# A change to a kernel

A Trainium2 kernel in Tile. Each change is traced through the code before it is run; then its result is given, and at the end why.

## The inputs

From the reference program:

~~~python
D_MODEL = 1024
BATCH = 1
SEQ = 512
DEPTH = 2
N_META = 16
MIX_WIDTH = D_MODEL
FOX_WIDTH = MIX_WIDTH // 2
RET_WIDTH = MIX_WIDTH - FOX_WIDTH
FOX_HEAD_DIM = 64
FOX_HEADS = FOX_WIDTH // FOX_HEAD_DIM
RET_HEADS = 4
RET_HEAD_DIM = RET_WIDTH // RET_HEADS
D_FF = -(-8 * D_MODEL // (3 * 256)) * 256
BLOCK_Q = 128
RET_CHUNK = 128
ROPE_BASE = 10000.0
EPS = 1e-6
FGATE_BIAS_MEAN = 3.0
RET_LOG_GAMMA = tuple(math.log(1.0 - 2.0 ** (-5 - h)) for h in range(RET_HEADS))
IN_SIZES = (FOX_WIDTH, FOX_WIDTH, FOX_WIDTH, FOX_HEADS, RET_WIDTH, RET_WIDTH, RET_WIDTH, RET_WIDTH)
IN_COLS = sum(IN_SIZES)
SPLIT_POINTS = tuple(int(v) for v in np.cumsum(IN_SIZES)[:-1])
kernel_name = "hymba_fox_retnet_hybrid"
_drawn_inputs = setup_inputs
def setup_inputs(seed: int = 0) -> dict:
    key = jax.random.key(seed)
    ks = jax.random.split(key, 12)
    f32 = jnp.float32
    x = jax.random.normal(ks[0], (BATCH, SEQ, D_MODEL), f32)
    meta_tokens = jax.random.normal(ks[1], (N_META, D_MODEL), f32)
    attn_norm = 1.0 + 0.02 * jax.random.normal(ks[2], (DEPTH, D_MODEL), f32)
    w_in = jax.random.normal(ks[3], (DEPTH, D_MODEL, IN_COLS), f32) * D_MODEL ** -0.5
    b_fgate = FGATE_BIAS_MEAN + 0.5 * jax.random.normal(ks[4], (DEPTH, FOX_HEADS), f32)
    ret_gn = 1.0 + 0.02 * jax.random.normal(ks[5], (DEPTH, RET_WIDTH), f32)
    w_out = jax.random.normal(ks[6], (DEPTH, MIX_WIDTH, D_MODEL), f32) * MIX_WIDTH ** -0.5
    ffn_norm = 1.0 + 0.02 * jax.random.normal(ks[7], (DEPTH, D_MODEL), f32)
    w_gate = jax.random.normal(ks[8], (DEPTH, D_MODEL, D_FF), f32) * D_MODEL ** -0.5
    w_up = jax.random.normal(ks[9], (DEPTH, D_MODEL, D_FF), f32) * D_MODEL ** -0.5
    w_down = jax.random.normal(ks[10], (DEPTH, D_FF, D_MODEL), f32) * D_FF ** -0.5
    final_norm = 1.0 + 0.02 * jax.random.normal(ks[11], (D_MODEL,), f32)
    return {"x": x, "meta_tokens": meta_tokens, "attn_norm": attn_norm, "w_in": w_in,
            "b_fgate": b_fgate, "ret_gn": ret_gn, "w_out": w_out, "ffn_norm": ffn_norm,
            "w_gate": w_gate, "w_up": w_up, "w_down": w_down, "final_norm": final_norm}
def setup_inputs(seed=0):
    import zlib
    import numpy as np
    out = dict(_drawn_inputs(seed))
    spreads = {}
    factors = {'ret_gn': 4.224, 'ffn_norm': 2.727, 'final_norm': 2.824}
    for name, (base, spread) in spreads.items():
        noise = np.random.default_rng([zlib.crc32(name.encode()), seed]).standard_normal(out[name].shape)
        drawn = base * np.exp(spread * noise) if base else spread * noise
        out[name] = __import__('jax').numpy.asarray(drawn.astype(out[name].dtype))
    for name, factor in factors.items():
        out[name] = (out[name] * factor).astype(out[name].dtype)
    return out
~~~

## The kernel

This version passes the check below. Parts that the changes do not touch are left out, as marked.

~~~python
import math
from contextlib import ExitStack
import numpy as np
import concourse.bass as bass
import concourse.tile as tile
from concourse import mybir
from concourse._compat import with_exitstack
F32 = mybir.dt.float32
F32R = mybir.dt.float32r
AF = mybir.ActivationFunctionType
ALU = mybir.AluOpType
D = 1024
NK = D // 128
SEQ = 512
META = 16
T = SEQ + META
DEPTH = 2
FH = 8
FP = FH // 2
RH = 4
DFF = 2816
NF = DFF // 128
ROUNDS = ((0, 2), (2, 6), (6, 10), (10, 14), (14, 18), (18, 22))
PLAIN = 2
SEVENTHS = (1, 2, 3, 4)
SEVEN = (0, 1, 2, 3)
HB = NK // 2
EPS = 1e-6
NBLK = SEQ // 128
TP = 128 * (NBLK + 1)
GAMMA = tuple(1.0 - 2.0 ** (-5 - h) for h in range(RH))
# ... lines 32 to 37 stand in the diff
    const = ctx.enter_context(tc.tile_pool(name="const", bufs=1))
# ... lines 39 to 46 stand in the diff
    pick = const.tile([32 + FH, FH], F32, name="pick")
    vec = const.tile([128, vecs.shape[1]], F32, name="vec")
    nc.scalar.dma_start(vec, vecs)
# ... lines 50 to 52 left out
    wide = tmp.tile([128, T], F32R, name="wide", tag="sg", bufs=1)[:, 0:512]
    nc.vector.memset(wide.bitcast(F32), 1.0)
    epsc = const.tile([128, 1], F32, name="epsc")
    nc.vector.memset(epsc, EPS)
    onec = const.tile([128, 1], F32, name="onec")
# ... lines 58 to 64 stand in the diff
            old, cm = phase.pop(side)
            cm.__exit__(None, None, None)
            phase.pop(old)
        if name:
            cm = tc.tile_pool(name=name, bufs=1, side=side, reuse_waits="tile")
            phase[side] = name, cm
            phase[name] = cm.__enter__()
    def enter_att(l):
# ... lines 73 to 77 left out
        for s in range(2):
            rest = slice(64 * (1 - s), 64 * (2 - s))
# ... lines 80 to 111 left out
    def sv(t, real, p0=0, p1=128):
        if real:
            return t[p0:p1, META:T]
        return t[p0:p1, 0:T].rearrange("p (a b) -> p a b", a=2)
    def pv(ps, real, p0=0, p1=128):
        if real:
            return ps[p0:p1, 0, 0:SEQ]
        return ps[p0:p1, :, 0:HALF]
# ... lines 120 to 125 left out
    def split(hi, lo, src, pinned=False):
        return [pin(f, pinned).ins for f in (nc.scalar.copy(hi, src), nc.vector.tensor_sub(lo, src, hi.bitcast(F32)))]
    jobs = []
    later = set()
    def fetch(j):
        job = jobs[j]
        if "load" in job:
            job["load"]()
        elif "raw" not in job:
            n = job["src"].shape[1]
            job["raw"] = wp.tile([128, NK, 128], F32, name="raw", tag="raw", bufs=4)
# ... lines 137 to 145 stand in the diff
        job = jobs[j]
        fetch(j)
# ... lines 148 to 161 stand in the diff
            c0 = job["split"]
            c1 = min(n, c0 + (2 if j < 2 and c0 < 4 else 4))
            size, hi, lo = job["w"][c0 // job["w"][0][0]]
            o = c0 % size
            hi, lo = hi[:, o:o + c1 - c0], lo[:, o:o + c1 - c0]
            marks, after, before = job["after"] or (None, None, None)
            with tc.high_priority() if j == 5 else tc.issue_after(marks[after]) if after else ExitStack():
# ... lines 169 to 174 left out
    def dense_steps(src, parts, pool=False, banks=False, ahead=(1, 4), own=None, wait=None, far=False, after=None):
        j = len(jobs)
        jobs.append({"src": src, "pool": pool, "own": own, "after": after})
        def chunk(k0, k, n, xs, cols, ps, done):
            def go():
# ... lines 180 to 184 left out
                size = jobs[j]["w"][0][0]
                _, hi, lo = jobs[j]["w"][(k0 + k) // size]
                wk = (k0 + k) % size
                xh, xl = xs(k)
                for i, (w, x) in enumerate(((hi, xh), (hi, xl), (lo, xh))):
                    for b, (c0, c1) in enumerate(cols):
                        nc.tensor.matmul(ps[1][b][:, 0:c1 - c0], w[:, wk, :], x[:, c0:c1],
                                         start=(k == 0 and i == 0), stop=(k == n - 1 and i == 2))
                if k == n - 1:
                    done(ps[0]) if wait is None else wait.append((ps[0], done))
                for half, at_step in enumerate(ahead):
                    if k0 + k == at_step:
# ... lines 197 to 202 stand in the diff
            ps = []
            steps += [chunk(k0, k, n, xs, cols, ps, done) for k in range(n)]
        return steps
    def run(steps):
        for f in steps:
            f()
    def late(f):
        later.add(f)
        return f
    def spread(steps, a, b):
        d = (b - a) / max(len(steps) - 1, 1)
        return [(a + (i + (0.8 if f in later else 0)) * d, f) for i, f in enumerate(steps)]
    def merge(base, *placed):
        todo = sorted((p for group in placed for p in group), key=lambda p: p[0])
        out = []
        for i, f in enumerate(base):
            while todo and todo[0][0] <= i:
# ... lines 220 to 229 stand in the diff
    def tt(name, dt=F32):
        tag, bufs = tags[name]
        return tmp.tile([128, T], dt, name=name, tag=tag, bufs=bufs)
    def at(tag, dt=F32R, shape=(128, T), bufs=None):
        return phase["att"].tile(list(shape), dt, name=tag, tag=tag, bufs=bufs)
    def fft(tag, dt=F32R, shape=(128, T), bufs=None):
        return phase["ffn"].tile(list(shape), dt, name=tag, tag=tag, bufs=bufs)
    def col_parts(src, cols, pinned=False):
# ... lines 238 to 247 left out
    def col_rstd(parts, n, cols, rname, pinned=False, aside=False, mark=None):
# ... lines 249 to 272 left out
    FULL = ((0, HALF), (HALF, T))
    REAL = ((META, T),)
# ... lines 275 to 278 left out
    def scale_split(st, gcol, cols, then=None):
# ... lines 280 to 293 left out
    def squares(st, cols, pinned=False, att=True):
# ... lines 295 to 313 left out
    def rstd(st, cols, rname="R", pinned=False):
# ... lines 315 to 317 left out
    V_ATTN, V_FFN, V_FIN, V_GN = 0, 2 * NK, 4 * NK, 5 * NK
    ROWS = ((0, 64), (64, 128))
# ... lines 320 to 322 left out
    def gate_weights(l, st, pinned=False):
# ... lines 324 to 344 left out
        for ps, (c0, c1) in zip(psf, FULL):
# ... lines 346 to 377 left out
    def fox_dense(l, g, ly, real, st):
        QC = REAL if real else FULL
        first = l + g == 0
# ... lines 381 to 426 left out
        return [dense_steps(w_in[l, 3 * g + i], [(0, lambda k: ly["x"][k], NK, c, f)], g > 0 or (i == 2 and not first), i == 2,
                            ((), (6, 6))[i] if first and i < 2 else (1, 4), own if first and i == 2 else None, ly["wait"] if first and i < 2 else None)
# ... lines 429 to 451 left out
            pt = take(pm_tiles, "pm") if b < 0 else p_tiles[0][:, PSTEP * b:PSTEP * b + nk]
# ... lines 453 to 532 left out
                    nc.tensor.transpose(rb[:, 128 * b:128 * b + 128], st["rows"][:, 128 * b:128 * b + 128], idt)
# ... lines 534 to 537 left out
        steps = []
# ... lines 539 to 553 left out
    KOFF = (0, 128, 256, 384, SEQ)
    KLEN = (128, 128, 128, 128, META)
    def ret_dense(l, hd, ly, real, st, which, other):
        QC = REAL if real else FULL
        def rope_done(nm, rl):
            def go(ps):
                xsw = tt("xsw")
                nc.scalar.copy(sv(xsw, rl, 0, 64), pv(ps, rl, 64, 128))
                nc.scalar.copy(sv(xsw, rl, 64, 128), pv(ps, rl, 0, 64))
                nc.vector.tensor_mul(sv(xsw, rl), sv(xsw, rl), sv(ly["sr"], rl))
                t1 = tt("tq")
                nc.vector.tensor_mul(sv(t1, rl), pv(ps, rl), sv(ly["cr"], rl))
                nc.vector.tensor_add(sv(t1, rl), sv(t1, rl), sv(xsw, rl))
                th = at(nm + "h")
                tl = at(nm + "l")
                split(sv(th, rl), sv(tl, rl), sv(t1, rl))
                st[nm] = (th, tl)
# ... lines 571 to 592 left out
        job = {"q": (0, QC, rope_done("rq", real)), "k": (1, FULL, rope_done("rk", False)),
               "v": (2, FULL, v_done), "g": (3, QC, g_done)}
# ... lines 595 to 597 left out
        QC = REAL if real else FULL
        qlo = META if real else 0
        kept = {}
# ... lines 601 to 692 left out
                            st["rest"] = nc.vector.tensor_sub(sv(sl, real), sv(sq, real), sv(sh, real).bitcast(F32)).ins
# ... lines 694 to 719 left out
    def add_h(m, real, after=None):
        def go(ps):
            if isinstance(ps, list):
                for t, (c0, c1) in zip(ps, REAL if real else FULL):
                    nc.vector.tensor_add(h[m][:, c0:c1], t[:, 0:c1 - c0], h[m][:, c0:c1])
            else:
                with tc.high_priority():
                    add = nc.vector.tensor_add(sv(h[m], real), pv(ps, real), sv(h[m], real))
                if after is not None:
                    after["added", m] = add.ins
        return go
    def out_proj(l, rnd, mix, real, after=None):
        cols = REAL if real else FULL
        xs = lambda k: mix[k]["mix"]
# ... lines 734 to 736 left out
        return sum([dense_steps(w_out[l, rnd, m2], [(4 * s, xs, 4, cols, add_h(2 * m2 + s, real, after[0] if after else None)) for s in range(2)],
                                rnd == 0 or m2 < 3, rnd == 1 and m2 == 1, () if rnd == 1 and m2 == 3 else (1, 4),
                                spent(m2) if rnd == 1 and 0 < m2 < 3 else None, far=rnd == 1 and m2 == 1, after=after[m2] if after and m2 else None) for m2 in range(NK // 2)], [])
    def ffn(l, st, real, last):
        QC = REAL if real else FULL
        t0 = META if real else 0
        w = (T - t0) // 2
        HC = ((t0, t0 + w), (t0 + w, T))
# ... lines 745 to 751 stand in the diff
        def act_tile(f):
            return fft(f"ah{f % 8}"), fft(f"al{f % 8}")
        def g_done(f):
            def go(ps):
                sg = tt("sg")
                if isinstance(ps, list):
                    for v, (c0, c1) in zip(ps, QC):
                        nc.vector.scalar_tensor_tensor(sg[:, c0:c1], v[:, 0:c1 - c0], RSC, st["R"][:, c0:c1],
                                                       ALU.mult, ALU.mult)
                else:
                    nc.vector.scalar_tensor_tensor(sv(sg, real), pv(ps, real), RSC, sv(st["R"], real), ALU.mult, ALU.mult)
                silu(sv(sg, real))
                sgs[f] = sg
            return go
        def u_done(f):
            def go(ps):
                u = tt("tq")
                with tc.high_priority() if f == PLAIN - 1 else ExitStack():
                    nc.vector.scalar_tensor_tensor(sv(u, real), pv(ps, real), RSC, sv(st["R"], real), ALU.mult, ALU.mult)
                nc.vector.tensor_mul(sv(u, real), sv(u, real), sv(sgs[f], real))
                fh, fl = act_tile(f)
                split(sv(fh, real), sv(fl, real), sv(u, real))
                acts[f] = (fh, fl)
            return go
        def x_forms(k):
            def go():
# ... lines 778 to 782 left out
                g0, g1 = vcol(V_FFN + l * NK + k), vcol(V_FFN + l * NK + HB + k)
# ... lines 784 to 786 left out
                for i, t in enumerate((sc[:, 1], s[:, 0])):
                    nc.vector.scalar_tensor_tensor(s[:, 1 + i], b[1], g1, t, ALU.mult, ALU.subtract)
                nc.vector.scalar_tensor_tensor(s[:, 3], a[1], g1, s[:, 2], ALU.mult, ALU.subtract)
                th, tl = (t[:, k % 2] for t in st["t"][k // 2])
                split(th, tl, s)
            return go
        def t_form(i):
            return lambda k: [t[:, k % 2, i] for t in st["t"][k // 2]]
# ... lines 795 to 817 stand in the diff
                        nc.tensor.matmul(bank()[:, 0:b.shape[-1]], a[:, o + k, :], b, start=(fresh and k == 0 and i == 0),
# ... lines 819 to 824 stand in the diff
            return [i for i in SEVENTHS if ROUNDS[i][0] <= f < ROUNDS[i][1]]
        def token_forms(f, u2):
            r = seventh(f)[0]
            f0 = ROUNDS[r][0]
            k = (f - f0) % 2
            first = [two(t)[:, 1] for t in acts[f0 + k]]
            if f - f0 < 2:
# ... lines 832 to 837 left out
            second, third = ([fft(f"f{n}{k}{p}", shape=(128, w)) for p in "hl"] if odd(r) else
# ... lines 839 to 849 left out
        def fourth_form(r, k):
            if k == 0:
                forms[r] = [tt("sqh", F32R), tt("sql", F32R)]
            c, d = (halves[k][:, i] for i in range(2))
            hi, lo = forms[r, 4, k] = [two(t)[:, k] for t in forms[r]]
            nc.vector.tensor_sub(c, c, d)
            split(hi, lo, c)
        def form(r, n):
            return lambda k: forms[r, n, k]
# ... lines 859 to 934 stand in the diff
                if "a" not in self.t:
# ... lines 936 to 944 stand in the diff
                with tc.high_priority() if self.f == PLAIN else ExitStack():
# ... lines 946 to 956 stand in the diff
                splits(hi, lo, a[:, HB:NK])
# ... lines 958 to 967 stand in the diff
            def keep(self, i):
                def go():
                    z, y, x = (self.bank(n)()[:, 0:w] for n in "zyx")
                    with tc.high_priority():
                        if i == 0:
                            nc.scalar.copy(z, x)
                        elif i == 1:
                            self.t["e"] = fft("e", F32, (128, 272), 2)[:, 0:w]
                            nc.scalar.copy(self.t["e"], y)
                        elif i == 2:
                            nc.vector.tensor_add(y, x, self.t["e"])
                        else:
                            nc.vector.tensor_add(self.t["e"], x, self.t["e"])
                return go
# ... lines 982 to 985 left out
                    nc.vector.scalar_tensor_tensor(two(sg), self.t["zy"][:, :, 0:w], RSC, two(st["R"]), ALU.mult, ALU.mult)
# ... lines 987 to 989 left out
            def done(self):
# ... lines 991 to 1000 left out
                if self.f - ROUNDS[seventh(self.f)[0]][0] < 2:
                    split(two(fh)[:, 0], two(fl)[:, 0], u2[:, 0])
                else:
                    split(fh[:, c], fl[:, c], u[:, c])
# ... lines 1005 to 1020 stand in the diff
                if t:
                    return
# ... lines 1023 to 1072 stand in the diff
            units[f + 1] = Unit(f + 1)
            heads[f + 1] = units[f + 1].head()
            return heads[f + 1][0]
        steps = []
        fills = []
        for r, (f0, f1) in enumerate(ROUNDS):
            for f in range(f0, f1):
# ... lines 1080 to 1087 stand in the diff
                    heads = {i: u.head() for i, u in units.items()}
                    steps += [s for i in range(2) for t in heads.values() for s in t[i]]
# ... lines 1090 to 1127 stand in the diff
            na, nb = PA[1] - PA[0], PB[1] - PB[0]
            fin = {}
            adds = []
            def add_part(m, c0, c1, bank):
                def go():
                    adds.append((m, bank()))
                    if c0 == t0 and m == 0:
                        return
                    for i, ps in adds:
                        f = nc.vector.tensor_add(h[i][:, c0:c1], ps[:, 0:c1 - c0], h[i][:, c0:c1])
                        if c0 > t0:
                            pin(f)
                    adds.clear()
                return go
            rnd = []
            for c0, c1 in (PA, PB):
                for m in range(NK):
                    ps = []
                    def bank(ps=ps, m=m, c0=c0):
                        if not ps:
                            if c0 == t0 and m < 2:
                                if "pair" not in fin:
                                    fin["pair"] = psum()
                                ps.append(fin["pair"][:, m])
# ... lines 1152 to 1158 stand in the diff
                nc.scalar.activation(fin["ya"][m // HB][:, m % HB], h[m][:, ca], AF.Copy, scale=gf[:, m:m + 1])
            def scale_b(*ms):
                for m in ms:
                    pin(nc.scalar.activation(fin["yb"][:, m], h[m][:, cb], AF.Copy, scale=gf[:, m:m + 1]))
            def square_b(m):
                if m == 0:
                    t, t2 = (fft("S", F32, (128, 4, w), 2) for _ in range(2))
# ... lines 1166 to 1253 left out
            places = [(end, after_a)] + [(end + n * (i + 1), f) for i, f in enumerate(
                (after_0, after_1, after_2, after_3, after_4, after_5, after_6, after_7))]
            steps += merge(rnd, places)
        for i in range(HB):
            steps.insert(NK + 4 + 7 * i, x_forms(i))
# ... lines 1259 to 1265 stand in the diff
        real = l == DEPTH - 1
        QC = REAL if real else FULL
        ly, ff = {"wait": []}, {}
        fox = [{} for _ in range(FP)]
        ret = [{} for _ in range(RH)]
# ... lines 1271 to 1283 left out
        plan = []
# ... lines 1285 to 1311 left out
        def more_ring(i):
            return lambda: convert(ff["first"][i])
# ... lines 1314 to 1322 left out
        def aside():
            for i, (ps, done) in enumerate(ly["wait"]):
                t = tt("tq")
                pin(nc.scalar.copy(sv(t, False), pv(ps, False)))
                ly["wait"][i] = t, done
            convert(4, NK, True)
        def scaled():
# ... lines 1330 to 1336 stand in the diff
            plan += [lambda: squares(ly, FULL)] + q[:7] + stats + q[7:] + gates + sums + k
        plan += v + [ropes]
        def ret_places(hd, *places):
            f = rs[hd]
            return list(zip(places, (f[0], f[1], f[2], f[4], f[3], f[5], f[6], f[7], f[8], f[9])))
        for g in range(2):
            main, rest = fs[g]
# ... lines 1344 to 1347 left out
        main, rest = fs[2]
# ... lines 1349 to 1351 left out
        main, rest = fs[3]
# ... lines 1353 to 1357 left out
        plan += merge(base, spread(main, 2, 46.5), spread(rest, 51, 56),
                      ret_places(2, 26, 23.5, 24.5, 32, 28, 33.5, 36, 56.5, 40.5, 57.5),
                      ret_places(3, 52, 45.5, 47.5, 57.5, 54.9, 58.5, 60, 64.1, 63, 64.2))
# ... lines 1361 to 1373 stand in the diff
    cos, sin = np.cos(ang), np.sin(ang)
    rope = np.stack([np.concatenate([cos, cos], 0), np.concatenate([-sin, sin], 0)]).astype(np.float32)
# ... lines 1376 to 1383 left out
def kernel(x, meta_tokens, attn_norm, w_in, b_fgate, ret_gn, w_out, ffn_norm, w_gate, w_up, w_down, final_norm):
# ... lines 1385 to 1391 left out
    cols = []
# ... lines 1393 to 1398 left out
    cols = np.concatenate(cols)
# ... lines 1400 to 1405 left out
    order = [0, 4, 1, 5, 2, 6, 3, 7]
# ... lines 1407 to 1412 left out
        "w_gate": tiles(a["w_gate"]),
        "w_up": tiles(a["w_up"]),
# ... lines 1415 to 1424 left out
    for n, v in ins.items():
        v = np.ascontiguousarray(v)
        arrays[n] = v
        args.append(nc.dram_tensor(n, v.shape, mybir.dt.from_np(v.dtype), kind="ExternalInput").ap())
    args.append(nc.dram_tensor("out_t", (NK, 128, SEQ), F32, kind="ExternalOutput").ap())
# ... lines 1430 to 1434 left out
~~~

## The check

Each version is built for the chip and then run in the instruction-level simulator with its race detector on. The run must end, and the outputs must be finite and agree with the reference within bounds. A version can fail by a data race, a semaphore race, a deadlock, NaN or inf, wrong values, a read of memory that it has not written, or a refusal by the build. The simulator fills memory that was never written with NaN and refuses most reads of bytes that still belong to an earlier tile. Tile gives a tile its slot at its first write; tiles of one tag take their slots in the order in which the code first writes them, while other ready work may be reordered; a deadlock over slots is found when the kernel is built.

## Change 1, to the kernel above

~~~diff
--- before.py
+++ after.py
@@ -32,6 +32,8 @@
 NEG = -1.0e30
 HALF = T // 2
 PSTEP = 416
+UP = 0
+LEAD = 14
 @with_exitstack
 def hybrid_kernel(ctx, tc, x_t, w_in, w_fl, w_out, w_gate, w_up, w_down, vecs, b_fg, rope, decay, mask, ident, out_t):
     nc = tc.nc
@@ -39,8 +41,6 @@
     state = ctx.enter_context(tc.tile_pool(name="state", bufs=1))
     wp = ctx.enter_context(tc.tile_pool(name="wp", bufs=2))
     tmp = ctx.enter_context(tc.tile_pool(name="tmp", bufs=2))
-    psd = ctx.enter_context(tc.tile_pool(name="psd", bufs=2, space=bass.MemoryType.PSUM))
-    psa = ctx.enter_context(tc.tile_pool(name="psa", bufs=4, space=bass.MemoryType.PSUM))
     h = [state.tile([128, T], F32, name=f"h{k}") for k in range(NK)]
     idt = const.tile([128, 128], F32, name="idt")
     msk = const.tile([128, T], F32, name="msk")
@@ -58,7 +58,7 @@
     nc.vector.memset(onec, 1.0)
     nc.gpsimd.memset(msk[:, 0:T - 128], 0.0)
     p_tiles, t_tiles, pm_tiles, v_tiles, end_tiles, q_tiles, k_tiles, f_tiles = [], [], [], [], [], [], [], []
-    rot = {"pm": 0}
+    rot = {"pm": 0, "": 0}
     phase = {}
     def enter(name, side="left"):
         if side in phase:
@@ -137,9 +137,12 @@
             if j > 1:
                 nc.sync.dma_start(job["raw"], job["src"]) if n == NK else \
                     nc.sync.dma_start(job["raw"][:, 0:n], job["src"])
-    def wring(tag):
-        pool = phase["ring"] if tag[0] == "f" else wp
-        return pool.tile([128, NK, 128], F32R, name=tag, tag=tag, bufs=3 if tag[0] == "f" else 2)
+    def slot(i):
+        pool, n, size = (phase["ring"], f"f{i - 2}", HB) if i > 1 else (wp, f"{i}", NK)
+        return [pool.tile([128, size, 128], F32R, name=p + n, tag=p + n, bufs=1) for p in ("whi", "wlo")]
+    def wring():
+        rot[""] += 1
+        return slot((rot[""] - 1) % 2)
     def convert(j, upto=NK, pinned=False):
         if j >= len(jobs):
             return
@@ -148,14 +151,14 @@
         if "make" in job:
             if "w" not in job:
                 n = job["n"]
-                hi, lo = (wring(job["ring"] + p) for p in ("whi", "wlo"))
+                hi, lo = job["home"]() if "home" in job else slot(job["slot"])
                 job["w"] = [(NK, hi, lo)]
                 job["make"](hi[:, 0:n], lo[:, 0:n])
             return
         n = job["src"].shape[1]
         if "w" not in job:
             job["w"] = job["own"]() if job["own"] else \
-                [(NK, *[wring(i) for i in ("whi", "wlo")])]
+                [(NK, *wring())]
             job["split"] = 0
         sub = nc.gpsimd.tensor_sub if job["pool"] else nc.vector.tensor_sub
         while job["split"] < min(n, upto):
@@ -197,6 +200,7 @@
                         convert(j + 1, 4 * half + 4)
                         if far:
                             convert(j + 2, 4 * half + 4)
+            go.use = j, 2
             return go
         steps = []
         for k0, xs, n, cols, done in parts:
@@ -220,10 +224,27 @@
                 out.append(todo.pop(0)[1])
             out.append(f)
         return out + [f for _, f in todo]
-    def psum():
-        return psd.tile([128, 2, 512], F32, name="psd", tag="psd")
-    def psum_a():
-        return psa.tile([128, 512], F32, name="psa", tag="psa")
+    def banks(ffn):
+        for cm in reversed(phase.pop("banks", [])):
+            cm.__exit__(None, None, None)
+        if ffn is None:
+            return
+        phase["banks"] = cms = [tc.tile_pool(name=n, bufs=k, space=bass.MemoryType.PSUM, reuse_waits="tile") for n, k in (("psd", 2), ("psa", 4))]
+        for n, cm in zip(("psd", "psa"), cms):
+            phase[n] = cm.__enter__()
+        rot.update(psd=0, psa=0, ffn=ffn)
+    def bank_tile(key, n, i, shape):
+        tag, bufs = key, n
+        if rot["ffn"]:
+            if i is None:
+                rot[key] += 1
+                i = rot[key] - 1
+            tag, bufs = f"{key}{i % n}", 1
+        return phase[key].tile([128, *shape], F32, name=tag, tag=tag, bufs=bufs)
+    def psum(i=None):
+        return bank_tile("psd", 2, i, (2, 512))
+    def psum_a(i=None):
+        return bank_tile("psa", 4, i, (512,))
     tags = {"tq": ("w", 4), "xsw": ("w", 4), "sq": ("w", 4), "sd": ("w", 4), "ol": ("w", 4), "z": ("w", 4),
             "z2": ("w", 4), "sqh": ("sqh", 1), "sql": ("sql", 1), "ge": ("nwt", 1), "r": ("w", 4),
             "sg": ("sg", 1), "R": ("R", 1), "nwt": ("nwt", 1), "ss": ("nwt", 1)}
@@ -745,7 +766,6 @@
         xs = lambda k: st["x"][k]
         sgs, acts = {}, {}
         held = []
-        turns = [len(jobs)]
         halves, forms = {}, {}
         def two(t):
             return t[:, t0:T].rearrange("p (a b) -> p a b", a=2)
@@ -795,23 +815,49 @@
         def x_block(row, col):
             c0, c1 = HC[col]
             return lambda k: [t[:, c0:c1] for t in st["x"][HB * row + k]]
-        def add_job(ring=None, **job):
-            job["ring"] = "f" if ring == "f" or ring is None and turns[0] % 2 else ""
-            turns[0] += ring is None
+        def add_job(**job):
             jobs.append(job)
             return len(jobs) - 1
-        def need(j):
-            for i in range(j, min(j + jobs[j].get("reach", 3), len(jobs))):
-                if i <= j or "make" in jobs[i]:
-                    convert(i)
+        def place_jobs(steps):
+            clock, first, final = [0], {}, {}
+            for n, s in enumerate(steps):
+                j, cost = getattr(s, "use", (None, 0))
+                clock.append(clock[-1] + cost)
+                first.setdefault(j, n)
+                final[j] = n
+            first.pop(None)
+            free = dict.fromkeys(range(5), -1)
+            begin = {}
+            order = sorted(first, key=first.get)
+            units = [j for j in order if jobs[j].get("unit")]
+            for i, j in enumerate(order):
+                if "make" not in jobs[j]:
+                    for s in ((2, 3), (UP,), (), (1 - UP,))[i]:
+                        free[s] = final[j]
+                    continue
+                if "home" in jobs[j]:
+                    begin.setdefault(first[j] - LEAD, []).append(j)
+                    continue
+                some = (UP,) if j in units else (0, 1) if jobs[j]["n"] == NK else [s for s in free if s != UP or first[j] > final[units[-1]]]
+                s = jobs[j]["slot"] = min(some, key=free.get)
+                n = first[j]
+                while n > free[s] + 1 and clock[n] > clock[first[j]] - LEAD:
+                    n -= 1
+                begin.setdefault(n, []).append(j)
+                free[s] = final[j]
+            def both(js, s):
+                def go():
+                    for j in js:
+                        convert(j)
+                    s()
+                return go
+            return [both(begin[n], s) if n in begin else s for n, s in enumerate(steps)]
         def splits(hi, lo, src):
             nc.scalar.copy(hi, src)
             nc.vector.tensor_sub(lo, src, hi.bitcast(F32))
         def product(j, o, x, bank, fresh, final, n=HB, done=None):
             def chunk(k):
                 def go():
-                    if k == 0:
-                        need(j)
                     _, hi, lo = jobs[j]["w"][0]
                     xh, xl = x(k)
                     for i, (a, b) in enumerate(((hi, xh), (hi, xl), (lo, xh))):
@@ -819,6 +865,7 @@
                                          stop=(k == n - 1 and i == 2), skip_group_check=not (fresh and final))
                     if k == n - 1 and done:
                         done()
+                go.use = j, 1
                 return go
             return [chunk(k) for k in range(n)]
         def seventh(f):
@@ -859,76 +906,84 @@
         def act_block(f0, row, col):
             return lambda k: [two(t)[:, col] for t in acts[f0 + 2 * row + k]]
         class Pair:
-            def __init__(self, r, p):
-                self.r, self.p = r, p
+            def __init__(self, r, p, other):
+                self.r, self.p, self.other = r, p, other
                 self.f0, self.f1 = ROUNDS[r]
                 self.t = {}
-                self.w1 = add_job("f", load=self.load, make=self.make1, n=NK)
-            def rest(self):
-                self.w2 = add_job(load=self.load, make=self.make2, n=6)
+                self.j = [add_job(load=self.load, make=m, n=n) for m, n in ((self.make1, 4), (self.make2, 4), (self.make3, 4), (self.make4, 2))]
             def load(self):
                 if "r" not in self.t:
                     t = self.t["r"] = wp.tile([128, NK, 128], F32, name="raw", tag="raw", bufs=4)
                     for i in range(2):
                         nc.sync.dma_start(t[:, HB * i:HB * i + HB], w_down[l, 2 * self.p + i, :, self.f0:self.f1])
             def make1(self, hi, lo):
+                splits(hi, lo, self.t["r"][:, 0:4])
+            def make2(self, hi, lo):
                 r = self.t["r"]
                 s = self.t["s"] = fft("S", F32, (128, HB, 128), 2)
-                splits(hi[:, 0:4], lo[:, 0:4], r[:, 0:4])
                 nc.vector.tensor_add(s[:, 2:4], r[:, 4:6], r[:, 6:8])
                 nc.vector.tensor_sub(s[:, 0:2], s[:, 2:4], r[:, 0:2])
-                splits(hi[:, 4:8], lo[:, 4:8], s)
-            def make2(self, hi, lo):
+                splits(hi, lo, s)
+            def make3(self, hi, lo):
+                r = self.t["r"]
+                nc.vector.tensor_sub(r[:, 4:6], r[:, 0:2], r[:, 4:6])
+                splits(hi, lo, r[:, 4:8])
+            def make4(self, hi, lo):
                 r, s = self.t["r"], self.t["s"]
-                nc.vector.tensor_sub(r[:, 4:6], r[:, 0:2], r[:, 4:6])
-                splits(hi[:, 0:4], lo[:, 0:4], r[:, 4:8])
                 nc.vector.tensor_sub(r[:, 2:4], r[:, 2:4], s[:, 0:2])
-                splits(hi[:, 4:6], lo[:, 4:6], r[:, 2:4])
+                splits(hi, lo, r[:, 2:4])
+            def home(self, n):
+                if n in (1, 6, 5):
+                    return shared()[:, self.p, (1, 6, 5).index(n)]
+                i, col = {2: (0, 0), 3: (0, 1), 4: (1, 0), 7: (1, 1)}[n]
+                return two(h[2 * self.p + i])[:, col]
             def bank(self, n):
                 def go():
                     if n not in self.t:
-                        if n == "x":
-                            self.t["x"] = psum_a()
+                        if n in (6, 5):
+                            ps = self.t["both"] = psum(self.other())
+                            self.t[6], self.t[5] = ps[:, 0], ps[:, 1]
                         else:
-                            ps = self.t["zy"] = psum()
-                            self.t["z"], self.t["y"] = ps[:, 0], ps[:, 1]
+                            self.t[n] = psum_a(spare(n in (2, 4)))
                     return self.t[n]
                 return go
-            def keep(self):
-                z, x = (self.bank(n)()[:, 0:w] for n in "zx")
-                with tc.high_priority():
-                    nc.scalar.copy(z, x)
-            def add(self, i, col, n):
+            def move(self, n, back):
                 def go():
-                    o = two(h[2 * self.p + i])
+                    self.bank(n)()
+                    if n in (6, 5):
+                        o, v = shared()[:, self.p, 1:3], self.t["both"][:, :, 0:w]
+                    else:
+                        o, v = self.home(n), self.t[n][:, 0:w]
                     with tc.high_priority():
-                        if col is None:
-                            nc.vector.tensor_add(o, self.t["zy"][:, :, 0:w], o)
-                        else:
-                            nc.vector.tensor_add(o[:, col], self.t[n][:, 0:w], o[:, col])
+                        nc.scalar.copy(o, v) if back else nc.scalar.copy(v, o)
                 return go
             def steps(self):
-                x, y, z = (self.bank(n) for n in "xyz")
-                r, b = self.r, lambda row, col: act_block(self.f0, row, col)
-                return (product(self.w1, 0, b(0, 0), x, True, False, 2, self.keep),
-                        product(self.w1, 4, form(r, 2), x, False, False, 2, self.add(0, 1, "x")),
-                        product(self.w1, 2, b(1, 0), z, False, True, 2),
-                        product(self.w1, 6, form(r, 1), y, True, False, 2, self.add(1, 1, "y")),
-                        product(self.w2, 0, form(r, 3), x, False, False, 2, self.add(1, 1, "x")),
-                        product(self.w2, 4, b(1, 1), y, False, True, 2, self.add(0, None, "zy")),
-                        product(self.w2, 2, form(r, 4), x, False, True, 2, self.add(1, 0, "x")))
+                b = lambda row, col: act_block(self.f0, row, col)
+                first = self.r == SEVENTHS[0]
+                x = {1: (0, 0, b(0, 0)), 2: (0, 2, b(1, 0)), 6: (1, 0, form(self.r, 2)), 5: (1, 2, form(self.r, 1)),
+                     7: (2, 0, form(self.r, 3)), 4: (2, 2, form(self.r, 4)), 3: (3, 0, b(1, 1))}
+                fresh = lambda n: first and n in (1, 6, 5)
+                return ({n: product(self.j[j], o, t, self.bank(n), fresh(n), True, 2, None if n == 6 else self.move(n, True)) for n, (j, o, t) in x.items()},
+                        {n: [] if fresh(n) else [self.move(n, False)] for n in x})
+            def join(self):
+                g = {n: self.home(n) for n in range(1, 8)}
+                for o, x, y in ((2, 2, 1), (1, 1, 6), (5, 1, 5), (3, 3, 5), (1, 1, 7), (4, 4, 1), (7, 7, 5)):
+                    nc.vector.tensor_add(g[o], g[x], g[y])
+        def shared():
+            if "shared" not in st:
+                st["shared"] = fft("pp", F32, (128, NK // 2, 3, w))
+            return st["shared"]
+        def spare(i):
+            return st["order"][2 + i]
         class Unit:
             def __init__(self, f):
                 self.f = f
                 self.t = {}
-                self.w1 = add_job(load=self.load, make=self.make1, n=NK)
+                self.w1 = [add_job(load=self.load, make=self.make1(i), n=HB) for i in range(2)]
             def second(self):
-                self.w2 = add_job(load=self.load, make=self.make2, n=NK)
+                self.w2 = add_job(load=self.load, make=self.make2, n=NK, unit=True)
             def third(self):
-                self.w3 = add_job(load=self.load, make=self.make3, n=NK)
-            def rest(self):
-                self.second()
-                self.third()
+                self.w3 = [add_job(load=self.load, make=self.make3(i), n=HB) for i in range(2)]
             def last(self):
                 self.w4 = add_job(load=self.load, make=self.make4, n=HB)
             def load(self):
@@ -936,9 +991,11 @@
                     for n, src, pool, tag, bufs in (("a", w_gate, wp, "raw", 4), ("b", w_up, phase["ffn"], "fraw", 2)):
                         self.t[n] = pool.tile([128, NK, 128], F32, name=tag, tag=tag, bufs=bufs)
                         nc.sync.dma_start(self.t[n], src[l, self.f])
-            def make1(self, hi, lo):
-                with tc.issue_after(st["ready"]) if self.f == PLAIN else ExitStack():
-                    splits(hi, lo, self.t["a"])
+            def make1(self, i):
+                def go(hi, lo):
+                    with tc.issue_after(st["ready"]) if self.f == PLAIN else ExitStack():
+                        splits(hi, lo, self.t["a"][:, HB * i:HB * i + HB])
+                return go
             def make2(self, hi, lo):
                 a, b = self.t["a"], self.t["b"]
                 s = self.t["s"] = fft("S", F32, (128, NK, 128), 2)
@@ -946,11 +1003,14 @@
                     nc.vector.tensor_add(s[:, HB:NK], b[:, 0:HB], b[:, HB:NK])
                     nc.vector.tensor_sub(s[:, 0:HB], s[:, HB:NK], a[:, 0:HB])
                     splits(hi, lo, s)
-            def make3(self, hi, lo):
-                a, b = self.t["a"], self.t["b"]
-                with tc.high_priority(60) if self.f == PLAIN else ExitStack():
-                    nc.vector.tensor_sub(b[:, 0:HB], a[:, 0:HB], b[:, 0:HB])
-                    splits(hi, lo, b)
+            def make3(self, i):
+                def go(hi, lo):
+                    a, b = (self.t[n][:, HB * i:HB * i + HB] for n in "ab")
+                    with tc.high_priority(60) if self.f == PLAIN else ExitStack():
+                        if i == 0:
+                            nc.vector.tensor_sub(b, a, b)
+                        splits(hi, lo, b)
+                return go
             def make4(self, hi, lo):
                 a, s = self.t["a"], self.t["s"]
                 nc.vector.tensor_sub(a[:, HB:NK], a[:, HB:NK], s[:, 0:HB])
@@ -958,10 +1018,12 @@
             def bank(self, n):
                 def go():
                     if n not in self.t:
+                        if "order" not in st:
+                            st["order"], st["zy"] = [rot["psa"] + i for i in range(4)], rot["psd"]
                         if n == "x":
-                            self.t["x"] = psum_a()
+                            self.t["x"] = psum_a(st["order"][self.f % 2])
                         else:
-                            ps = self.t["zy"] = psum()
+                            ps = self.t["zy"] = psum(st["zy"] + self.f)
                             self.t["z"], self.t["y"] = ps[:, 0], ps[:, 1]
                     return self.t[n]
                 return go
@@ -1005,16 +1067,16 @@
                 token_forms(self.f, u2)
             def head(self):
                 x, z = (self.bank(n) for n in "xz")
-                return (product(self.w1, 0, x_block(0, 0), x, True, False, done=self.keep(0)),
-                        product(self.w1, HB, x_block(1, 0), z, False, True))
+                return (product(self.w1[0], 0, x_block(0, 0), x, True, False, done=self.keep(0)),
+                        product(self.w1[1], 0, x_block(1, 0), z, False, True))
             def rows(self):
                 x, y = (self.bank(n) for n in "xy")
                 return (product(self.w2, HB, t_form(0), y, True, False, done=self.keep(1)),
                         product(self.w2, 0, t_form(2), x, False, False),
-                        product(self.w3, 0, t_form(1), x, False, False, done=self.keep(3)),
+                        product(self.w3[0], 0, t_form(1), x, False, False, done=self.keep(3)),
                         product(self.w4, 0, x_block(1, 1), y, False, True, done=self.gated),
-                        product(self.w3, HB, t_form(3), x, False, True, done=self.done))
-        def down_job(p, f0, f1):
+                        product(self.w3[1], 0, t_form(3), x, False, True, done=self.done))
+        def down_jobs(p, f0, f1):
             n = f1 - f0
             t = {}
             def load():
@@ -1023,50 +1085,60 @@
                 t["r"] = wp.tile([128, NK, 128], F32, name="raw", tag="raw", bufs=4)
                 for s in range(2):
                     nc.sync.dma_start(t["r"][:, s * n:s * n + n], w_down[l, 2 * p + s, :, f0:f1])
-            return add_job(load=load, make=lambda hi, lo: splits(hi, lo, t["r"][:, 0:2 * n]), n=2 * n)
-        def down(j, s, m, f0, f1, banks, kept=False):
+            def job(s, k):
+                return add_job(load=load, make=lambda hi, lo: splits(hi, lo, t["r"][:, s * n:s * n + k * n]), n=k * n)
+            if last and n == HB and p < 2:
+                return [(job(0, 2), s * n) for s in range(2)]
+            js = [job(0, 2)] if 2 * n <= HB else [job(s, 1) for s in range(2)]
+            if last and n == HB and p == 3:
+                t1 = []
+                for s, j in enumerate(js):
+                    jobs[j]["home"] = lambda s=s: room(t1, s)
+            return [(j, 0) for j in js]
+        def room(t, s):
+            if not t:
+                t.append(fft("tl1", shape=(128, 2, 4, w)).rearrange("p a b c -> p (a b c)")[:, 0:4 * HB * 128].rearrange("p (i a b) -> p i a b", i=4, a=HB))
+            return t[0][:, 2 * s], t[0][:, 2 * s + 1]
+        def quarter(j, p, f0, i, col):
+            t = {}
+            o = two(h[2 * p + i])[:, col]
+            def bank():
+                if not t:
+                    t[0] = psum_a(spare(col))
+                return t[0]
+            def move(back):
+                def go():
+                    v = bank()[:, 0:w]
+                    with tc.high_priority():
+                        nc.scalar.copy(o, v) if back else nc.scalar.copy(v, o)
+                return go
+            return [move(False)], product(j, 2 * i, lambda k: [two(t)[:, col] for t in acts[f0 + k]], bank, False, True, 2, move(True))
+        def apply(p):
+            a, b = two(h[2 * p]), two(h[2 * p + 1])
+            nc.vector.tensor_sub(a[:, 1], a[:, 1], b[:, 1])
+            nc.vector.tensor_sub(b[:, 0], b[:, 0], b[:, 1])
+        def down(j, m, f0, f1):
             n = f1 - f0
             ps = []
-            def place():
-                ps.append([psum_a() for _ in HC] if banks else psum())
-                with tc.high_priority():
-                    if banks:
-                        for v, (c0, c1) in zip(ps[0], HC):
-                            nc.scalar.copy(v[:, 0:w], h[m][:, c0:c1])
-                    else:
-                        nc.scalar.copy(ps[0][:, :, 0:w], two(h[m]))
             def chunk(k):
                 def go():
                     if k == 0:
-                        need(j)
-                        if not kept:
-                            ps.append([psum_a() for _ in HC] if banks else psum())
-                    t = ps[0] if banks else [ps[0][:, b] for b in range(2)]
-                    cols = QC if real and not banks and not kept else HC
+                        ps.append(psum())
+                    cols = QC if real else HC
                     _, hi, lo = jobs[j]["w"][0]
                     fh, fl = acts[f0 + k]
                     for i, (a, b) in enumerate(((hi, fh), (hi, fl), (lo, fh))):
-                        for v, (c0, c1) in zip(t, cols):
-                            nc.tensor.matmul(v[:, 0:c1 - c0], a[:, s * n + k, :], b[:, c0:c1],
-                                             start=(k == 0 and i == 0 and not kept), stop=(k == n - 1 and i == 2), skip_group_check=kept)
+                        for v, (c0, c1) in enumerate(cols):
+                            nc.tensor.matmul(ps[0][:, v, 0:c1 - c0], a[:, k, :], b[:, c0:c1], start=(k == 0 and i == 0), stop=(k == n - 1 and i == 2))
                     if k == n - 1:
-                        if kept:
-                            with tc.high_priority():
-                                if banks:
-                                    for v, (c0, c1) in zip(t, HC):
-                                        nc.scalar.copy(h[m][:, c0:c1], v[:, 0:w])
-                                else:
-                                    nc.scalar.copy(two(h[m]), ps[0][:, :, 0:w])
-                        elif banks:
-                            for v, (c0, c1) in zip(t, HC):
-                                nc.vector.tensor_add(h[m][:, c0:c1], v[:, 0:c1 - c0], h[m][:, c0:c1])
-                        else:
-                            nc.vector.tensor_add(sv(h[m], real), pv(ps[0], real), sv(h[m], real))
+                        nc.vector.tensor_add(sv(h[m], real), pv(ps[0], real), sv(h[m], real))
+                go.use = j, 2
                 return go
-            steps = [chunk(k) for k in range(n)]
-            return (place, steps) if kept else steps
+            return [chunk(k) for k in range(n)]
         def own():
-            return [(NK, wring("fwhi"), wring("fwlo"))]
+            return [(HB, *slot(i)) for i in (2, 3)]
+        def apart():
+            return [(HB, *[t[:, 0:HB * 128].rearrange("p (a b) -> p a b", a=HB) for t in act_tile(i)]) for i in (6, 7)]
         def follow(f):
             if f <= PLAIN or f + 1 == NF:
                 return []
@@ -1080,8 +1152,8 @@
                 if f < PLAIN:
                     if f == 0:
                         st["first"] = range(len(jobs), len(jobs) + 3)
-                    steps += dense_steps(w_gate[l, f], [(0, xs, NK, QC, g_done(f) if f else held.append)], banks=f == 1, own=own, far=f == 1, after=st["after"][2 * f])
-                    steps += dense_steps(w_up[l, f], [(0, xs, NK, QC, u_done(f))], own=None if f else own, far=f == 0, after=st["after"][1 + 2 * f])
+                    steps += dense_steps(w_gate[l, f], [(0, xs, NK, QC, g_done(f) if f else held.append)], banks=f == 1, own=apart if f else own, far=f == 1, after=st["after"][2 * f])
+                    steps += dense_steps(w_up[l, f], [(0, xs, NK, QC, u_done(f))], far=f == 0, after=st["after"][1 + 2 * f])
                     continue
                 if f == PLAIN:
                     units = {i: Unit(i) for i in (f, f + 1)}
@@ -1090,38 +1162,37 @@
                 u = units[f]
                 z = [] if f < PLAIN + 2 else heads[f][1]
                 p, g0, g1 = fills.pop(0)
-                seven = r - 1 in SEVENTHS and p in SEVEN
-                after = r - 1 in SEVENTHS and p + 1 in SEVEN or r in SEVENTHS and f == f1 - 1 and 0 in SEVEN
-                if seven:
-                    pair = Pair(r - 1, p)
-                    u.rest()
-                    pair.rest()
-                    u.last()
-                    jobs[u.w3]["reach"] = 5 if after else 4
-                    d, (y, x2, x3, y2, x4) = pair.steps(), u.rows()
-                    steps += d[0] + y + x2 + z + [u.keep(2)] + d[2] + d[1] + d[3] + x3 + d[4] + y2 + d[5] + d[6] + follow(f) + x4
-                    if r in SEVENTHS and f == f1 - 1:
-                        steps += [lambda r=r, k=k: fourth_form(r, k) for k in range(2)]
-                    continue
                 u.second()
-                j = down_job(p, g0, g1)
-                jobs[j]["reach"] = 4 if after else 3
                 u.third()
                 u.last()
-                (p0, d0), (p1, d1) = (down(j, s, 2 * p + s, g0, g1, b, True)
-                                      for s, b in enumerate((not real or f < PLAIN + 2, f == PLAIN)))
                 y, x2, x3, y2, x4 = u.rows()
-                i = (g1 - g0) // 2
-                steps.insert(len(steps) - HB, p0)
-                steps += d0[:i] + y + x2 + z + [u.keep(2), p1] + d0[i:] + d1[:i] + x3 + d1[i:] + y2 + follow(f) + x4
+                k2 = [u.keep(2)]
+                if r - 1 in SEVENTHS:
+                    pair = Pair(r - 1, p, lambda f=f: st["zy"] + f + 1)
+                    d, b = pair.steps()
+                    late = [[lambda r=r, k=k: fourth_form(r, k)] if r in SEVENTHS and f == f1 - 1 else [] for k in range(2)]
+                    steps += b[1] + b[2] + y + b[6] + x2 + d[1] + d[2] + z + k2 + b[7] + d[6] + d[5] + d[7] + b[4] + x3 + y2 + b[3] + d[4] + late[0] + follow(f) + x4 + d[3] + late[1]
+                    if r - 1 == SEVENTHS[-1]:
+                        steps.append(pair.join)
+                    continue
+                j = down_jobs(p, g0, g1)[0][0]
+                (b0, d0), (b1, d1), (b2, d2), (b3, d3) = (quarter(j, p, g0, i, c) for i in range(2) for c in range(2))
+                if f == PLAIN:
+                    steps += b0 + b1 + y + x2 + k2 + d0 + d1 + b2 + x3 + b3 + y2 + d2 + x4 + d3
+                else:
+                    steps += b0 + b1 + y + x2 + d0 + z + k2 + b2 + d1 + b3 + follow(f) + x3 + y2 + d2 + x4 + d3
+                steps.append(lambda p=p: apply(p))
             fills = [(p, f0, f1) for p in range(NK // 2)]
         n = f1 - f0
-        js = [down_job(p, f0, f1) for p, _, _ in fills]
+        js = [j for p, _, _ in fills for j in down_jobs(p, f0, f1)]
+        def turn_banks():
+            rot["psa"], rot["psd"] = st["order"][3], st["zy"] + NF
+        steps.append(turn_banks)
         def woven(groups, n0):
             g = groups[:n0]
             return [f for p in g for f in p[:-1]] + [p[-1] for p in g] + [f for p in groups[n0:] for f in p]
         if not last:
-            steps += woven([down(js[p], s, 2 * p + s, f0, f1, False) for p in range(NK // 2) for s in range(2)], 2)
+            steps += woven([down(js[m][0], m, f0, f1) for m in range(NK)], 2)
         else:
             PA, PB = (t0, t0 + 272), (t0 + 272, T)
             ca, cb = slice(*PA), slice(*PB)
@@ -1152,7 +1223,7 @@
                             else:
                                 ps.append(psum_a())
                         return ps[0]
-                    rnd.append(product(js[m // 2], m % 2 * n, lambda k, c0=c0, c1=c1: [t[:, c0:c1] for t in acts[f0 + k]],
+                    rnd.append(product(*js[m], lambda k, c0=c0, c1=c1: [t[:, c0:c1] for t in acts[f0 + k]],
                                    bank, True, True, n, add_part(m, c0, c1, bank)))
             rnd = woven(rnd, 5)
             def scale_a(m):
@@ -1259,7 +1330,7 @@
         steps.insert(NK + 4, lambda: g_done(0)(held[0]))
         steps.insert(NK + 4, lambda: rstd(st, QC))
         steps.insert(4, lambda: squares(st, QC, False, False))
-        return steps
+        return place_jobs(steps)
     gf = const.tile([128, NK], F32, name="gf")
     nc.vector.tensor_scalar_mul(gf, vec[:, V_FIN:V_FIN + NK], RSC)
     def layer(l):
@@ -1330,7 +1401,7 @@
             t, done = ly["wait"].pop(0)
             done(t)
         sums = [lambda: forget_sums(l, ly)]
-        plan = [lambda: enter_att(l), start]
+        plan = [lambda: banks(False), lambda: enter_att(l), start]
         if l == 0:
             plan += [lambda: squares(ly, FULL, True, False)] + qk[:-2] + [first_parts] + gates + qk[-2:] + stats + [aside] + sums + [scaled] * 2
         else:
@@ -1361,13 +1432,14 @@
         plan += [start_ring, op[3], op[7], op[11], op[15]] + op[16:28] + [more_ring(1)] + op[28:]
         ff["after"] = [(ret[3], "gated", "mixed"), (ret[3], "gated", ("added", 6)), (ff, "ready", None), (ff, "ready", None)]
         up = ffn(l, ff, real, real)
-        plan += [lambda: enter("ffn"), start_ffn, more_ring(2)] + up
+        plan += [lambda: enter("ffn"), lambda: banks(True), start_ffn, more_ring(2)] + up
         return plan
     plan = [f for l in range(DEPTH) for f in layer(l)]
     with tc.manual_schedule(engines={mybir.EngineType.PE}):
         run(plan)
     enter(None, "right")
     enter(None)
+    banks(None)
 def _tables():
     inv = (np.float32(10000.0) ** (-np.arange(0, 128, 2, dtype=np.float32) / np.float32(128))).astype(np.float32)
     ang = np.arange(T, dtype=np.float32)[None, :] * inv[:, None]
~~~

### Trace

1. Hunks in order.
 - UP and LEAD constants are added. The PSUM pools psd/psa leave the top level.
 - `rot` gains key "".
 - `slot(i)`/`wring()` replace rotating weight tags: slots 0,1 are 8-wide tiles in wp, and slots 2..4 are 4-wide tiles in the ring pool.
 - Made jobs take `home` or `slot`. Chunks carry `go.use`.
 - `banks`, `bank_tile`, `psum(i)`, `psum_a(i)` name PSUM banks by index in the ffn.
 - `place_jobs` chooses slots and conversion positions.
 - `Pair` now keeps seven products in homes: 1, 6, 5 in a new "pp" tile and 2, 3, 4, 7 in quarters of h. `move` carries them into and out of PSUM, and `join` combines them.
 - `Unit` splits w1 and w3 and indexes its banks.
 - `down_jobs`, `room`, `quarter`, `apply`, `down`, `apart` are new or rewritten. The f loop, tail, plan and close call them.

2. PSUM capacity. psd is 2 × two banks and psa is 4 × one bank, 8 banks in all. In the ffn the tags become psd0, psd1, psa0..psa3 with one buffer each: again 8. `banks(True)` pops the old pools first in reverse order. The space closes.

3. SBUF. The old ring held "fwhi"/"fwlo" with 3 buffers of 8·128·4 = 4096 bytes, 24576 bytes. Now slots 2..4 take 3·2·2048 = 12288. "pp" adds 4·3·264·4 = 12672 bytes in layer 0. Net growth there is 384 bytes. `room` asks for tag "tl1" with 2·4·w·4 bytes, 8192 at w = 256; whether that tag existed at that size is in left-out lines. The full total cannot be formed.

4. `room` view: 128×(2·4·256) flattened gives 2048 elements, and 4·HB·128 = 2048. It fits exactly, since the use needs `last`, where w = 256. `apart` takes 512 of an act tile's 528 elements. Both views are in range.

5. Slots in `place_jobs`. Dense jobs come first as g0, u0, g1, u1, charged with (2,3), (0,), (), (1,). The real slot of u0 follows the parity of `rot[""]`. Visible jobs before u0 in layer 0: 12 fox + 16 ret + 8 out = 36, less 2 for `spent` and 1 for the first `own`, gives 33. That would put u0 in slot 1, but `own` in fox_dense is left out and may itself call `wring` (34, then slot 0). Layer 1 adds 2+12+16+6 = 36, which keeps parity. The question stays open on unseen lines, with no failure shown.

6. Does any pair bank collide in order with a unit bank? At trip f, `both` is `psum(st["zy"]+f+1)` and unit f uses `st["zy"]+f`, so the other tag. Unit f+1 first touches its z in trip f+1's `z`, because `follow(f)` issues only `heads[f+1][0]`, into x at `order[(f+1)%2]`. The last use of `both` is `d[6] + d[5]`, with `move(6, True)` skipped and `move(5, True)` copying both, before that. x and spare banks are order[0..1] and order[2..3]. No crossing.

7. Accumulation onto copied data: `move(n, False)` writes PSUM by ScalarE, then the product has start=False. The PSUM page says ScalarE does not change has_written, so the bits must already be set by an earlier matmul. For psd, unit f−1's z and y products wrote columns 0:w of those banks. For spare banks, order[2], order[3] are the two indices just before the ring position, which in layer 0 are g1's pair, 264 wide. Later uses in the f loop never start again there, except products 1, 6, 5 in the first round, which set 0:w. Layer 1's g1 bank layout is in left-out lines.

8. `quarter`: with n = 2, 2n = 4 ≤ HB, one job holds r[0:4] and the offset `2*i` + k picks row block i. Output goes to `two(h[2p+i])[:, col]`. Round 0 is thus added correctly to h: C11, C12, C21, C22 at (0,0), (0,1), (1,0), (1,1).

9. Products of `Pair`. r[0:2]=A11, r[2:4]=A12, r[4:6]=A21, r[6:8]=A22. make2 gives S1 = A21+A22 in s[2:4], S2 = S1−A11 in s[0:2]. make3 gives S3 = A11−A21 and keeps A22. make4 gives A12−S2. The offsets match: 1 = A11·B11, 2 = A12·B21, 6 = S2·form2, 5 = S1·form1, 7 = S3·form3, 4 = A22·form4, 3 = S4·B22. make3 overwrites r[4:6] only after make2 read it, in job order. These agree with the removed code's operands.

10. What should the sums be? The removed steps give C11 = P1+P2. C12 takes x = P1+P6, then y = P5+P3. C22 takes y = P5 and x = P1+P6+P7. C21 takes x after P4: P1+P6+P7+P4.

11. `join` by hand. (2,2,1): g2 = G2+P1. (1,1,6): g1 = P1+P6. (5,1,5): g5 = P1+P6+P5. (3,3,5): g3 = G3+P1+P6+P5. (1,1,7): g1 = P1+P6+G7. (4,4,1): g4 = G4+P1+P6+G7. (7,7,5): g7 = G7+P1+P6+P5. The products match step 10.

12. What must the starting residual be? Homes 2, 3, 4, 7 begin with h already in them, and 1, 6, 5 begin fresh. G7 starts at h22, which lands in C22 once and also in C21 through (1,1,7) and (4,4,1). So G4 must start at h21−h22. G3 reaches C12 with no G7, since (1,1,7) comes after (3,3,5), so G3 must start at h12 unchanged.

13. `apply(p)` runs `tensor_sub(a[:, 1], a[:, 1], b[:, 1])` and then `tensor_sub(b[:, 0], b[:, 0], b[:, 1])`. The second line is the needed one. The first makes G3 = h12−h22, and nothing in `join` adds h22 back. C12 ends short by h22, for h[2p] in the second half of the tokens.

14. Is `apply` reached, and how often? At r = 1, f = 2..5, fills hold p = 0..3 from (0, 2), and r−1 = 0 is not in SEVENTHS. Each p therefore meets `apply` once. At r = 2..5 the `Pair` branch runs, with `join` at r = 5 since r−1 = 4. Both layers do this. A middle trip (r = 3) only adds products. The last down projection of (18,22) adds plain products and repairs nothing.

15. Size of the error: h22 is the residual stream of channel block 2p+1, of the order of the input x or larger. It is subtracted from block 2p for half the tokens, in both layers. The final norm cannot hide that. The values stay finite.

16. Forecast: wrong values are certain on every schedule if the build and run complete. Slot parity (step 5) and the unseen space total are only possible earlier stops. The first expected failure is the reference comparison, from the extra subtraction in `apply`.

Verdict before the run: it gives wrong values (chance of passing: 4 in 100).

### Result

The version deadlocked.

~~~text
DeadlockException: Deadlock detected!
Tile whi0_17121 (needed by I-17123, InstTensorCopy from kernel.py::856) is waiting for a slot of tag 'whi0' (without tag= or offset=, a tile's tag is its name) of pool 'wp' (bufs=1); all of that tag's slots are held by whi0_17025.
Tile whi1_17139 (needed by I-17141, InstTensorCopy from kernel.py::856) is waiting for a slot of tag 'whi1' (without tag= or offset=, a tile's tag is its name) of pool 'wp' (bufs=1); all of that tag's slots are held by whi1_17056.
If the tiles on a line above must be live at the same time, raise bufs= for their tag or give some of them another tag.
  line 1502, in kernel: with tile.TileContext(nc) as tc:
~~~

## Trying a fix

Two conversions by `splits` wait for `whi0` and `whi1`, held by whi0_17025 and whi1_17056. In layer 1's `down_jobs`, `[(job(0, 2), s * n) for s in range(2)]` calls `job` once per `s`. So p = 0 and p = 1 make four eight-wide jobs, which `place_jobs` may put only in slots 0 and 1. Blocks 0 and 1 keep their tiles until their PB products; blocks 2 and 3 need the same slots within PA. Since `free[s]` then exceeds `first[j]`, `n` stays at `first[j]`, and the PE's program order closes the cycle. A repair must supply one job per pair, shared at offsets 0 and 4, as `s * n` intends; more buffers would only store duplicates. Step 13's extra subtraction in `apply`, hidden by this stop, goes too.

~~~diff
--- before.py
+++ after.py
@@ -1089,5 +1089,6 @@
                 return add_job(load=load, make=lambda hi, lo: splits(hi, lo, t["r"][:, s * n:s * n + k * n]), n=k * n)
             if last and n == HB and p < 2:
-                return [(job(0, 2), s * n) for s in range(2)]
+                j = job(0, 2)
+                return [(j, s * n) for s in range(2)]
             js = [job(0, 2)] if 2 * n <= HB else [job(s, 1) for s in range(2)]
             if last and n == HB and p == 3:
@@ -1115,6 +1116,5 @@
             return [move(False)], product(j, 2 * i, lambda k: [two(t)[:, col] for t in acts[f0 + k]], bank, False, True, 2, move(True))
         def apply(p):
-            a, b = two(h[2 * p]), two(h[2 * p + 1])
-            nc.vector.tensor_sub(a[:, 1], a[:, 1], b[:, 1])
+            b = two(h[2 * p + 1])
             nc.vector.tensor_sub(b[:, 0], b[:, 0], b[:, 1])
         def down(j, m, f0, f1):
~~~

Two eight-wide jobs remain for two eight-wide slots. The two jobs of p = 2 fit in the other three slots, and p = 3 has its own home, so no tail job needs a slot held through PB. With the first subtraction gone, home 3 starts at h12 and home 4 at h21 minus h22, as `join` needs. No tile is added. The remaining risk is PSUM bits or a tile lifetime resting on left-out lines; a pass is more likely. Chance of passing: 77 in 100.

The patched version passed the check.

The pass, in the simulator and not on a chip, confirms that one job for each of p = 0 and p = 1 ends the slot cycle and that the values agree without the extra subtraction. Neither hunk was run alone. The patch cures the fault and adds no order or buffer; it gives up two duplicate conversions, one for p = 0 and one for p = 1. The word "must" in the try is too strong: two more eight-wide slots in `slot`, offered by `some`, would also give the four jobs separate places, but the duplicates would remain, and whether SBUF has the room rests on left-out lines. Widening `some` alone would not do, since slots 2 to 4 are only `HB` wide.

## Why change 1 failed

A single-buffer slot admits a tile only after the last use of the one before; `tc.manual_schedule` keeps the PE to program order, so that use may not stand behind a matmul that needs the new tile. The code and the message give the rule. Before the change, `js = [down_job(p, f0, f1) for p, _, _ in fills]` made one job per pair, and `js[m // 2], m % 2 * n` shared it.

On a chip. The build stops while the instructions are being ordered, so no program exists and nothing reaches a chip.

The trace in hindsight. No step counted the tail jobs or gave them slots. Step 5 followed `place_jobs` for the dense jobs only, and step 4 took from `down_jobs` just the fit of `room`. Step 16 treated a stop in the build as merely possible. Counting the wide jobs live across `for c0, c1 in (PA, PB):` against the two places in `(0, 1) if jobs[j]["n"] == NK` would have shown it.

Step 6 is false on one point: unit f+1 first touches its z in trip f, inside `follow(f)`, because `done=self.keep(0)` ends `heads[f+1][0]` and runs `nc.scalar.copy(z, x)`. The step's conclusion stands, since `follow(f)` comes after `d[6] + d[5]`.

Step 7 is loose too: of products 1, 6 and 5 only 1 goes to a spare bank; 6 and 5 go to `psum(self.other())`.

Steps 9 to 13 recount correctly, and the patched version passes without the subtraction that step 13 names. Wrong values from it were never seen in a run, since the build stopped first; step 16's ranking fails for that reason. The slot parity left open in step 5 did not stop the patched version.

To carry over. When a change assigns weight tiles to single-buffer slots, count the jobs of each width that are live at the same time, as here across both passes of the final loop, and check that `min(some, key=free.get)` never returns a slot whose last use follows the new job's first use. Watch for a job-creating call inside a comprehension.
